# A change to a kernel

A Trainium2 kernel in raw Bass. Each change is traced through the code before it is run; then its result is given, and at the end why.

## The inputs

From the reference program:

~~~python
D_MODEL = 1024
BATCH = 1
SEQ = 256
DEPTH = 2
HEAD_DIM = 64
EPS = 1e-6
DA_HEADS = 4
DA_QK = HEAD_DIM
DA_V = 2 * HEAD_DIM
DA_WIDTH = DA_HEADS * DA_V
Q_BLOCK = 128
ROPE_THETA = 500000.0
ROT_DIM = HEAD_DIM // 4
SC_WIDTH = 256
SC_GROUPS = 4
CONV_W = 3
GLA_HEADS = 4
GLA_DK = 32
GLA_DV = 64
GLA_KW = GLA_HEADS * GLA_DK
GLA_VW = GLA_HEADS * GLA_DV
GLA_GATE_RANK = 16
GLA_GATE_TEMP = 16.0
GLA_CHUNK = 64
MIX_WIDTH = DA_WIDTH + SC_WIDTH + GLA_VW
IN_SIZES = (DA_HEADS * 2 * DA_QK, DA_HEADS * 2 * DA_QK, DA_WIDTH,
            SC_WIDTH, SC_WIDTH, SC_WIDTH,
            GLA_KW, GLA_KW, GLA_VW, GLA_VW, GLA_GATE_RANK)
IN_WIDTH = 3088
PEER_HEADS = 8
PEER_NKEYS = 128
PEER_EXPERTS = PEER_NKEYS * PEER_NKEYS
PEER_HALF = 128
PEER_QDIM = 2 * PEER_HALF
PEER_TOPK = 16
PEER_TOKEN_BLOCK = 128
N_MIXERS = 2
N_ATTN_LAYERS = (DEPTH + 1) // 2
N_RET_LAYERS = DEPTH // 2
NORM_EPS = 1e-6
N_NORMS = 6
D_FF = 2816
DILATED_GROUPS = ((128, 1), (512, 4), (2048, 16))
H_A = 16
def setup_inputs(seed=0):
    out = dict(first_inputs(seed))
    for name, value in second_inputs(seed + 1).items():
        if name != "x":
            out[name + "_2"] = value
    return out
def setup_inputs(seed=0):
    import zlib
    import numpy as np
    out = dict(_drawn_inputs(seed))
    spreads = {}
    factors = {'gla_norm': 3.687, 'norm_ffn': 3.923}
    for name, (base, spread) in spreads.items():
        noise = np.random.default_rng([zlib.crc32(name.encode()), seed]).standard_normal(out[name].shape)
        drawn = base * np.exp(spread * noise) if base else spread * noise
        out[name] = __import__('jax').numpy.asarray(drawn.astype(out[name].dtype))
    for name, factor in factors.items():
        out[name] = (out[name] * factor).astype(out[name].dtype)
    return out
~~~

## The kernel

This version passes the check below. Parts that the changes do not touch are left out, as marked.

~~~python
import concourse.bass as bass
from concourse import mybir
from concourse.alu_op_type import AluOpType as ALU
from contextlib import ExitStack, contextmanager
import math
import numpy as np
f32 = mybir.dt.float32
u32 = mybir.dt.uint32
i32 = mybir.dt.int32
ACT = mybir.ActivationFunctionType
AX = mybir.AxisListType.X
P = 128
SEQ = 256
NT = SEQ // P
D = 1024
KD = D // P
DEPTH = 2
EPS = 1e-6
QH = 4
QK = 64
COL_Q, COL_K, COL_V, COL_B, COL_C, COL_H, COL_GQ, COL_GK, COL_GV, COL_GR, COL_LR = (
# ... lines 22 to 43 left out
RH = 4
RV = 2048
CH = 512
SLOT = KD * CH
C_ID, C_MASK, C_SEL, C_BD, C_IOTA, C_INV = 0, 128, 384, 388, 644, 660
# ... lines 49 to 89 left out
    def at(self):
        v = self.n
        for reg, per in self.turns:
            v = reg * per + v
        return v
    def add(self, k=1):
        self.n += k
        return self.at()
    def one(self):
        self.n += 1
        return 1
# ... lines 101 to 103 left out
        before = {t: t.n for t in counted}
# ... lines 105 to 120 left out
def program(nc, a, out, scratch, plan):
    ctx = ExitStack()
    with ctx:
        def sb(name, shape, dt=f32):
            return ctx.enter_context(nc.sbuf_tensor(name, shape, dt))
        def sem(name):
            return ctx.enter_context(nc.semaphore(name))
        x = sb("x", [P, NT, D])
        xn = sb("xn", [P, NT, D])
# ... lines 130 to 134 left out
        ident = tab[:, C_ID:C_ID + P]
# ... lines 136 to 139 left out
        st = sb("st", [P, 64])
        junk = sb("junk", [P, D])
# ... lines 142 to 216 left out
        ptmp = part(2, CH, at=0)
# ... lines 218 to 243 left out
        xnflat = xn[:, :, :].rearrange("p t n -> p (t n)")
# ... lines 245 to 247 left out
        pb = ctx.enter_context(nc.psum_tensor("pb", [P, 8, CH], f32))
        pflat = pb[:, :, :].rearrange("p b n -> p (b n)")
        filled = [sem("bank_filled_for_act"), sem("bank_filled_for_dve")]
        took = [sem("bank_taken_by_act"), sem("bank_taken_by_dve")]
# ... lines 252 to 256 left out
        grow_ready = [sem("gains_ready_0"), sem("gains_ready_1")]
        onehot_ready, toep_stored, rtab_ready = sem("onehot_ready"), sem("bias_rows_stored"), sem("ret_tables_ready")
        dve_pe, act_pe = sem("dve_wrote_for_pe"), sem("act_wrote_for_pe")
        dve_act, act_dve = sem("dve_wrote_for_act"), sem("act_wrote_for_dve")
        dve_pool, pool_dve = sem("dve_wrote_for_pool"), sem("pool_wrote_for_dve")
        pool_act, act_pool = sem("pool_wrote_for_act"), sem("act_wrote_for_pool")
        pe_dve, pe_act = sem("pe_summed_for_dve"), sem("pe_summed_for_act")
        pool_set = sem("pool_set_constants")
        own_dve, own_act, own_pool = sem("own_dve"), sem("own_act"), sem("own_pool")
# ... lines 266 to 281 left out
        for stage, n in plan:
# ... lines 283 to 291 left out
        for l in range(DEPTH):
# ... lines 293 to 303 left out
            for b in range(2):
                params.append((a["conv_w"][l][:, b * P:(b + 1) * P].rearrange("j p -> p j"), convw[:, l, b, :]))
        PAR = 16 * len(params)
        @block.tensor
        def _(pe):
            given = [Tally(), Tally()]
            from_dve, from_act = Tally(), Tally()
            filledw = [Tally(), Tally()]
            slot, spent = [0], [1]
            def ring(e):
                return pb[:, 4 + e + 2 * ((given[e].n - 1) % 2), :]
# ... lines 315 to 321 left out
            def chunk_natural(src, readers, banks=None, first=True, last=True):
                s = next_slot()
                pe.wait_ge(w_ready[s], filledw[s].add(16))
                wk = w[:, s, :].rearrange("p (k n) -> p k n", k=KD)
                for t in range(NT):
                    if banks is None:
                        pe.wait_ge(took[readers[t]], given[readers[t]].add(1))
                        o = ring(readers[t])
                    else:
                        o = pb[:, banks[t], :]
                    for k in range(KD):
                        ins = nc.tensor.matmul(o, src[:, k, t * P:(t + 1) * P], wk[:, k, :],
                                               start=first and k == 0, stop=last and k == KD - 1)
                        if t == 0 and k == 0:
                            release(ins)
                    if banks is None:
# ... lines 338 to 340 left out
            def chunk_transposed(readers=(0, 1)):
                s = next_slot()
                pe.wait_ge(w_ready[s], filledw[s].add(16))
                wk = w[:, s, :].rearrange("p (k n) -> p k n", k=KD)
                for m in range(CH // P):
                    e = readers[m % 2]
                    pe.wait_ge(took[e], given[e].add(1))
                    o = ring(e)
                    for k in range(KD):
                        ins = nc.tensor.matmul(o[:, 0:SEQ], wk[:, k, m * P:(m + 1) * P], hT[:, k, :],
                                               start=k == 0, stop=k == KD - 1)
# ... lines 352 to 356 left out
            sums, filledwd = Tally(), [Tally(), Tally()]
            def transpose_into(e, ins_):
                pe.wait_ge(took[e], given[e].add(1))
                o = ring(e)
                for j, tile in enumerate(ins_):
# ... lines 362 to 371 stand in the diff
                natural_to_hT(xn)
                pe.wait_ge(par_ready, PAR)
                pe.wait_ge(took[1], given[1].add(1))
                o = ring(1)
                for k in range(KD):
                    ins = nc.tensor.matmul(o[0:RANK, 0:SEQ], wtail[:, L, k, :], hT[:, k, :],
                                           start=k == 0, stop=k == KD - 1)
# ... lines 379 to 386 left out
                o = ring(1)
                nc.tensor.matmul(o[:, 0:SEQ], gatew[0:RANK, L, :], lrT[0:RANK, :],
                                 start=True, stop=True).then_inc(filled[1], 1)
                cols = [COL_GQ, COL_GK] + [COL_Q + P * b for b in range(4)] + [COL_K + P * b for b in range(4)]
                cols += [COL_B, COL_B + P, COL_C, COL_C + P]
                for n in range(7):
                    if n == 1:
                        pe.wait_ge(dve_pe, from_dve.add(1))
                    transpose_into(n % 2, [proj[:, t, cols[2 * n + b]:cols[2 * n + b] + P]
# ... lines 396 to 399 left out
                def scores(u):
# ... lines 401 to 403 left out
                    elif maps.n:
                        maps.add(2)
                    for m in range(2):
                        r = slice(m * QK, (m + 1) * QK)
                        ins = nc.tensor.matmul(pb[:, 2 + m, 0:(t + 1) * P],
# ... lines 409 to 413 left out
                pe.wait_ge(dve_pe, from_dve.add(1))
                transpose_into(0, [kd[:, t * P:(t + 1) * P] for t in range(NT)])
                for u, (t, h) in enumerate(ATT_UNITS):
                    pe.wait_ge(dve_pe, from_dve.add(1))
# ... lines 418 to 422 left out
                    o = ring(1)
# ... lines 424 to 428 left out
                    if u in GLA_CONTRACTIONS:
                        c = GLA_CONTRACTIONS[u]
                        if c % 2 == 0:
                            pe.wait_ge(dve_pe, from_dve.add(1))
# ... lines 433 to 450 left out
                pe.wait_ge(act_pe, from_act.add(NT))
# ... lines 452 to 469 left out
                pe.wait_ge(dve_pe, from_dve.add(1))
# ... lines 471 to 511 left out
            def swiglu():
# ... lines 513 to 528 left out
                def down(j, free_w=True, last=False):
                    s = j % 2
                    pe.wait_ge(wd_ready[s], filledwd[s].add(16))
                    pe.wait_ge(dve_pe, from_dve.add(2))
# ... lines 533 to 558 left out
            def dilated():
# ... lines 560 to 587 left out
                for u, (h, t) in enumerate(units):
                    pe.wait_ge(act_pe, from_act.add(1))
# ... lines 590 to 609 left out
            def retention():
# ... lines 611 to 620 left out
                pe.wait_ge(dve_pe, from_dve.add(1))
                for h in range(RH):
                    pe.wait_ge(took[1], given[1].add(1))
                    o = ring(1)
# ... lines 625 to 630 left out
                    pe.wait_ge(dve_pe, from_dve.add(1))
                    for d, t in ((0, 0), (0, 1), (1, 0), (1, 1)):
                        js = range(t + 1) if d == 0 else range(t, NT)
                        for j in js:
                            ins = nc.tensor.matmul(pb[:, 2 * d + t, :], rp[:, h % 2, 2 * d + j, t * P:(t + 1) * P],
                                                   rg[:, j, h * CH:(h + 1) * CH],
                                                   start=j == js[0], stop=j == js[-1])
                        ins.then_inc(pe_dve, sums.one())
                pe.wait_ge(dve_pe, from_dve.add(2))
                for r, dst in enumerate((hT, xn)):
                    for c in range(KD // 2):
                        base = RV + r * D + 2 * c * P
# ... lines 643 to 646 left out
                xnT = xn[:, :, :].rearrange("p t n -> p (t n)").rearrange("p (k s) -> p k s", k=KD)
                for r, src in enumerate((hT, xnT)):
                    for c in range(2):
                        ins = chunk_natural(src, None, banks=(c, 2 + c), first=r == 0, last=r == 1)
                ins.then_inc(pe_dve, sums.one())
                mark.setdefault("sums", []).append(sums.n)
# ... lines 653 to 656 left out
            pe.wait_ge(dve_pe, from_dve.add(1))
            for stage, L in plan:
                {"mixer": mixer, "experts": experts}[stage](L) if stage in ("mixer", "experts") else \
                    {"swiglu": swiglu, "dilated": dilated, "retention": retention, "final": lambda: None}[stage]()
        @block.vector
        def _(dve):
# ... lines 663 to 665 left out
            from_act, from_pool, from_pe = Tally(), Tally(), Tally()
            norms, cell = [0], [0]
            def bank():
                return pb[:, 5 + 2 * ((got.n - 1) % 2), :]
            def told():
                cell[0] = (cell[0] + 1) % 4
                return V.tensor_copy(cells[:, cell[0]:cell[0] + 1], tab[:, 0:1])
            def gains_row():
                n = norms[0]
                norms[0] += 1
# ... lines 676 to 685 stand in the diff
                for t in range(NT):
                    ins = V.scalar_tensor_tensor(out=(xn if dst is None else dst)[:, t, :], in0=x[:, t, :],
                                                 scalar=st[:, 4 + t:5 + t], in1=g, op0=ALU.mult, op1=ALU.mult)
                    if signal:
                        ins.then_inc(dve_pe, 1)
                    else:
                        ins.then_inc(own_dve, own.one())
                        dve.wait_ge(own_dve, own.at())
            def hT_banks():
                for c in (1, 3):
                    dve.wait_ge(filled[1], got.add(1))
                    V.tensor_copy(hT[:, 2 * c:2 * c + 2, :], two(bank())).then_inc(took[1], 1)
# ... lines 698 to 722 stand in the diff
                dve.wait_ge(own_dve, own.at())
                inv = tab[:, C_INV:C_INV + ROT]
                for t in range(NT):
                    V.tensor_scalar(trig[:, 2, t, :], inv, posf[:, t:t + 1], None, ALU.mult).then_inc(own_dve, own.one())
# ... lines 727 to 740 left out
                told().then_inc(dve_act, 1)
                dve.wait_ge(act_dve, from_act.add(1))
                V.tensor_scalar(trig[:, 5], trig[:, 4], -1.0, math.pi / 2, ALU.mult, ALU.add).then_inc(dve_act, 1)
                dve.wait_ge(act_dve, from_act.add(1))
            def mixer(L):
                lam_init = 0.8 - 0.6 * math.exp(-0.3 * L)
                def scores(u):
# ... lines 748 to 751 left out
                    for m in range(2):
                        V.tensor_tensor(s[:, m, :], pb[:, 2 + m, 0:k], mask2[:, SEQ - k:SEQ],
# ... lines 754 to 756 left out
                    V.reduce_max(st[:, c:c + 2], s, AX).then_inc(own_dve, own.one())
                    dve.wait_ge(own_dve, own.at())
                    V.tensor_scalar(st[:, c + 2:c + 4], st[:, c:c + 2], -QK ** -0.5, None,
                                    ALU.mult).then_inc(dve_act, 1)
                sel = tab[:, C_SEL:C_SEL + GH].unsqueeze(1)
                def differences(t):
# ... lines 763 to 765 left out
                    V.tensor_tensor(M[:, t], bi, bj, ALU.subtract).then_inc(dve_pool, 1)
                norm()
# ... lines 768 to 772 left out
                with turns(dve, 3, {got: 2}) as i:
                    for s in range(2):
                        dve.wait_ge(filled[1], got.add(1))
                        V.tensor_copy(proj[:, 1, bass.ds(i * 2 * CH + s * CH, CH)], bank()).then_inc(took[1], 1)
# ... lines 777 to 780 left out
                V.tensor_scalar(lg[:], zg[:], 0.0, None, ALU.min).then_inc(dve_act, 1)
                qk = proj[:, :, 0:2 * CH].rearrange("p t (b e) -> p t b e", b=16)
# ... lines 783 to 796 left out
                told().then_inc(dve_pe, 1)
# ... lines 798 to 800 left out
                for m in range(2):
                    V.tensor_tensor_reduce(out=junk[:, m * QK:(m + 1) * QK], in0=lamrow[:, L, 2 * m, :],
                                                in1=lamrow[:, L, 2 * m + 1, :], scale=1.0, scalar=0.0,
                                                op0=ALU.mult, op1=ALU.add, accum_out=st[:, 16 + m:17 + m]).then_inc(own_dve, own.one())
                dve.wait_ge(own_dve, own.at())
                told().then_inc(dve_act, 1)
                dve.wait_ge(act_dve, from_act.add(1))
# ... lines 808 to 825 left out
                told().then_inc(dve_act, 1)
                dve.wait_ge(act_dve, from_act.add(1))
                V.tensor_tensor(st[:, 22:23], st[:, 21:22], st[:, 20:21], ALU.subtract).then_inc(own_dve, own.one())
                dve.wait_ge(own_dve, own.at())
                V.tensor_scalar(st[:, 23:24], st[:, 22:23], lam_init, None, ALU.subtract).then_inc(own_dve, own.one())
# ... lines 831 to 835 left out
                dve.wait_ge(act_dve, from_act.add(1))
# ... lines 837 to 846 left out
                told().then_inc(dve_pe, 1)
                for u, (t, h) in enumerate(ATT_UNITS):
                    dve.wait_ge(act_dve, from_act.add(1))
                    k = (t + 1) * P
                    c = 36 + 2 * (u % 3)
                    V.reciprocal(st[:, 42:44], st[:, c:c + 2]).then_inc(own_dve, own.one())
                    dve.wait_ge(own_dve, own.at())
                    V.tensor_scalar(st[:, 44:45], st[:, 43:44], st[:, 23:24], None, ALU.mult).then_inc(own_dve, own.one())
# ... lines 855 to 857 left out
                    V.scalar_tensor_tensor(out=aN[:, u % 2, 0:k], in0=sS[:, u % 3, 1, 0:k], scalar=st[:, 44:45],
                                           in1=sS[:, u % 3, 0, 0:k], op0=ALU.mult,
                                           op1=ALU.add).then_inc(dve_pe, 1)
# ... lines 861 to 866 left out
                    if u in GLA_PRODUCTS:
# ... lines 868 to 870 left out
                        V.tensor_tensor(M[:, g], M[:, g], kj.broadcast_to([P, 4, SUB, SUB]),
                                        ALU.mult).then_inc(dve_pe, 1)
# ... lines 873 to 911 left out
                V.reduce_sum(st[:, 40:48], sq.rearrange("p (b e) -> p b e", b=8), AX).then_inc(own_dve, own.one())
                dve.wait_ge(own_dve, own.at())
                V.tensor_scalar(st[:, 40:48], st[:, 40:48], 1.0 / P, EPS, ALU.mult, ALU.add).then_inc(own_dve, own.one())
# ... lines 915 to 917 left out
                V.reduce_sum(st[:, 48:56], sq[:, 0:2 * SEQ].rearrange("p (b e) -> p b e", b=8), AX).then_inc(own_dve, own.one())
                dve.wait_ge(own_dve, own.at())
                V.tensor_scalar(st[:, 48:56], st[:, 48:56], 1.0 / GDV, EPS, ALU.mult, ALU.add).then_inc(dve_pool, 1)
                dve.wait_ge(pool_dve, from_pool.add(1))
                V.tensor_scalar(junk[:, 0:P], gainrow[:, L, :], 1.0 - lam_init, None, ALU.mult).then_inc(own_dve, own.one())
# ... lines 923 to 926 left out
                V.tensor_tensor(oda8, oda8, st[:, 40:48].unsqueeze(2).broadcast_to([P, 8, P]), ALU.mult).then_inc(own_dve, own.one())
                V.tensor_tensor(og8, og8, st[:, 48:56].unsqueeze(2).broadcast_to([P, 8, GDV]), ALU.mult).then_inc(own_dve, own.one())
                dve.wait_ge(own_dve, own.at())
                V.tensor_tensor(oda8, oda8, junk[:, 0:P].unsqueeze(1).broadcast_to([P, 8, P]), ALU.mult).then_inc(own_dve, own.one())
                V.tensor_tensor(og8, og8, glarow[:, L, :].unsqueeze(1).broadcast_to([P, 8, GDV]), ALU.mult).then_inc(own_dve, own.one())
                dve.wait_ge(own_dve, own.at())
                V.tensor_tensor(og8, og8, sg8, ALU.mult).then_inc(dve_pe, 1)
# ... lines 934 to 941 left out
            def experts(L):
# ... lines 943 to 946 left out
                def route(s, j, used_v):
# ... lines 948 to 1010 left out
                    V.tensor_scalar(eid[:, j, :], eidf[:], float(L * NKEY * NKEY), None,
                                    ALU.add).then_inc(dve_pool, 1)
                junks = (junk[:], junk2[:])
                def dots(j):
                    for k in range(TOPK):
                        dve.wait_ge(u_ready[k % RING], urows[k % RING].add(16))
                        dve.wait_ge(u_used, used.at() + k - 1 + RING)
                        V.tensor_tensor_reduce(out=junks[k % 2], in0=urow[:, k % RING, :], in1=xcur[:], scale=1.0,
                                               scalar=0.0, op0=ALU.mult, op1=ALU.add,
                                               accum_out=hdot[:, j, k:k + 1]).then_inc(u_used, 1)
                    used.add(TOPK)
                    dve.wait_ge(u_used, used.at() + RING)
                    V.tensor_copy(rsm[:, j, 3:4], rsm[:, j, 0:1]).then_inc(dve_act, 1)
                    dve.wait_ge(act_dve, from_act.add(1))
                    V.reciprocal(rsm[:, j, 2:3], rsm[:, j, 1:2]).then_inc(own_dve, own.one())
                    dve.wait_ge(own_dve, own.at())
                    V.scalar_tensor_tensor(out=wgt[:, j, :], in0=gel[:, j, :], scalar=rsm[:, j, 2:3],
                                           in1=gex[:, j, :], op0=ALU.mult, op1=ALU.mult).then_inc(dve_act, 1)
# ... lines 1029 to 1049 left out
                for t in range(NT):
                    for h in range(2):
                        s = slice(h * CH, (h + 1) * CH)
                        V.tensor_tensor(x[:, t, s], pb[:, 2 * t + h, :], x[:, t, s], ALU.add).then_inc(own_dve, own.one())
# ... lines 1054 to 1056 left out
            def swiglu():
                norm()
                hT_banks()
                def hidden(j):
                    for m in range(2):
                        dve.wait_ge(act_dve, from_act.add(1))
                        V.tensor_tensor(ffh[:, j % 2, m, :], ffs[:, j % 2, m, :],
                                        pb[:, 4 + 2 * (j % 2) + m, SEQ:2 * SEQ], ALU.mult).then_inc(dve_pe, 1)
# ... lines 1065 to 1070 left out
            def dilated():
# ... lines 1072 to 1075 left out
                for g in range(NG):
                    dve.wait_ge(filled[1], got.add(1))
                    V.tensor_copy(xnflat[0:AH, g * TOEPW:(g + 1) * TOEPW], bank()[0:AH, :]).then_inc(took[1], 1)
                with turns(dve, NG, {got: 10}) as g:
                    for dst, c0 in ((qT2, 0), (qT2, 4), (kT2, 0), (kT2, 4)):
                        for m in (1, 3):
                            dve.wait_ge(filled[1], got.add(1))
                            V.tensor_copy(dst[:, bass.ds(g * KD + c0 + m, 1), :], bank()[:, 0:SEQ].unsqueeze(1)).then_inc(took[1], 1)
                    for c in range(2):
                        dve.wait_ge(filled[1], got.add(1))
                        V.tensor_copy(v2[:, 1, bass.ds(g * D + c * CH, CH)], bank()).then_inc(took[1], 1)
                units = [(h, t) for h in range(AH) for t in range(NT)]
                def scores(u):
# ... lines 1089 to 1099 left out
                    V.reduce_max(st[:, c:c + 1], s.rearrange("p g k -> p (g k)"), AX).then_inc(own_dve, own.one())
                    dve.wait_ge(own_dve, own.at())
                    V.tensor_scalar(st[:, c + 4:c + 5], st[:, c:c + 1], -1.0, None, ALU.mult).then_inc(dve_act, 1)
# ... lines 1103 to 1105 left out
                for u, (h, t) in enumerate(units):
# ... lines 1107 to 1109 left out
                    V.reciprocal(r, st[:, 24 + u % 3:25 + u % 3]).then_inc(own_dve, own.one())
# ... lines 1111 to 1116 left out
                told().then_inc(dve_pe, NT)
# ... lines 1118 to 1120 left out
            def retention():
# ... lines 1122 to 1124 left out
                dve.wait_ge(act_dve, from_act.add(1))
                V.tensor_scalar(dlg[:, 2, :], dlg[:, 1, :], -1.0, 1.0, ALU.mult, ALU.add).then_inc(own_dve, own.one())
                dve.wait_ge(own_dve, own.at())
                told().then_inc(dve_act, 1)
# ... lines 1129 to 1136 left out
                dve.wait_ge(act_dve, from_act.add(1))
# ... lines 1138 to 1143 left out
                V.tensor_scalar(dlg[:, 6, :], dlg[:, 5, :], -1.0, None, ALU.mult).then_inc(dve_act, 1)
# ... lines 1145 to 1150 left out
                told().then_inc(dve_pool, 1)
# ... lines 1152 to 1162 left out
                with turns(dve, 6, {got: 2}) as i:
                    for s in range(2):
                        dve.wait_ge(filled[1], got.add(1))
                        V.tensor_copy(rg[:, 1, bass.ds(i * 2 * CH + s * CH, CH)], bank()).then_inc(took[1], 1)
                dve.wait_ge(took[0], mark["vg"] + 2)
                dve.wait_ge(took[1], got.at() + 2)
                told().then_inc(dve_act, 1)
                dve.wait_ge(pool_dve, from_pool.add(1))
                told().then_inc(dve_pe, 1)
                for h in range(RH):
                    dve.wait_ge(pool_dve, from_pool.add(1))
# ... lines 1174 to 1183 left out
                    told().then_inc(dve_act, 1)
                    if h:
                        dve.wait_ge(act_dve, from_act.add(4))
                        combine(h - 1)
                    told().then_inc(dve_pe, 1)
                    for n in range(4):
                        dve.wait_ge(pe_dve, from_pe.add(1))
                        V.bn_stats(bns[:, n, :], pb[:, n, :]).then_inc(own_dve, own.one())
# ... lines 1192 to 1195 left out
                    V.tensor_scalar(st[:, 2:6], mv[:, :, 1], EPS, None, ALU.add).then_inc(dve_pool, 1)
                    dve.wait_ge(pool_dve, from_pool.add(1))
                    V.scalar_tensor_tensor(out=st[:, 12:16], in0=mv[:, :, 0], scalar=-1.0, in1=st[:, 8:12],
                                           op0=ALU.mult, op1=ALU.mult).then_inc(dve_act, 1)
                dve.wait_ge(act_dve, from_act.add(4))
                combine(RH - 1)
                told().then_inc(dve_pe, NT)
# ... lines 1203 to 1208 left out
            xnT = xn[:, :, :].rearrange("p t n -> p (t n)").rearrange("p (k s) -> p k s", k=KD)
            def combine(h):
                for t in range(NT):
                    f = rg[:, t, RV + h * CH:RV + (h + 1) * CH]
                    g = rg[:, t, 2 * RV + h * CH:2 * RV + (h + 1) * CH]
# ... lines 1214 to 1221 left out
            V.memset(ones[:], 1.0).then_inc(dve_pe, 1)
            dve.wait_ge(tab_ready, 16)
            dve.wait_ge(x_ready, 16)
            for stage, L in plan:
                if stage == "mixer":
                    mixer(L)
                elif stage == "experts":
                    experts(L)
                elif stage == "final":
                    norm(x, signal=False)
                else:
                    {"swiglu": swiglu, "dilated": dilated, "retention": retention}[stage]()
            told().then_inc(x_done, 1)
        @block.scalar
        def _(act):
# ... lines 1237 to 1239 left out
            from_dve, from_pool, from_pe, diags = Tally(), Tally(), Tally(), Tally()
            posts = [0]
            def bank():
                return pb[:, 4 + 2 * ((got.n - 1) % 2), :]
            def two(b):
                return b.rearrange("p (a s) -> p a s", a=2)
            def hT_banks(dst):
# ... lines 1247 to 1257 stand in the diff
                A.activation(trig[:, 1], trig[:, 2], ACT.Sin)
                A.activation(trig[:, 4], trig[:, 2], ACT.Abs).then_inc(act_dve, 1)
# ... lines 1260 to 1265 stand in the diff
                with turns(act, 3, {got: 2}) as i:
                    for s in range(2):
                        act.wait_ge(filled[0], got.add(1))
                        A.activation(proj[:, 0, bass.ds(i * 2 * CH + s * CH, CH)], bank(), ACT.Copy).then_inc(took[0], 1)
                act.wait_ge(dve_act, from_dve.add(1))
# ... lines 1271 to 1274 left out
                A.activation(qb[:], qb[:], ACT.Exp, scale=-1.0).then_inc(own_act, own.one())
                act.wait_ge(own_act, own.at())
                A.activation(qb[:], qb[:], ACT.Ln, bias=1.0).then_inc(act_dve, 1)
# ... lines 1278 to 1280 left out
                act.wait_ge(dve_act, from_dve.add(1))
                A.activation(st[:, 20:22], st[:, 16:18], ACT.Exp).then_inc(act_dve, 1)
                act.wait_ge(dve_act, from_dve.add(1))
                for c in range(NCH):
                    s = slice(c * CHUNK, (c + 1) * CHUNK)
                    A.activation(kd[:, s], cb[:, s], ACT.Exp, bias=cb[:, (c + 1) * CHUNK - 1:(c + 1) * CHUNK], scale=-1.0)
                A.activation(mid[:, :, :, :], mid[:, :, :, :], ACT.Exp)
                A.activation(eb[:], cb[:], ACT.Exp).then_inc(act_dve, 1)
                def exponentials(u):
                    t, h = ATT_UNITS[u]
                    k = (t + 1) * P
                    act.wait_ge(dve_act, from_dve.add(1))
                    for m in range(2):
                        c = 26 + 4 * (u % 3) + m
                        o = 36 + 2 * (u % 3) + m
                        ins = A.activation(sS[:, u % 3, m, 0:k], sS[:, u % 3, m, 0:k], ACT.Exp,
                                           bias=st[:, c:c + 1], scale=QK ** -0.5, accum_out=st[:, o:o + 1])
                    ins.then_inc(act_dve, 1)
                def weights(t):
                    act.wait_ge(pe_act, from_pe.add(1))
                    o = pb[:, t, 0:CHUNK * GH].rearrange("p (i h) -> p h i", h=GH)
                    for r in (slice(0, SUB), slice(CHUNK, CHUNK + SUB)):
# ... lines 1303 to 1308 left out
                for u, (t, h) in enumerate(ATT_UNITS):
# ... lines 1310 to 1314 left out
                    if u in GLA_EXPONENTIALS:
                        act.wait_ge(pool_act, from_pool.add(1))
                        g = GLA_EXPONENTIALS[u]
                        A.activation(M[:, g], M[:, g], ACT.Exp).then_inc(decays_ready, 1)
                    if u in GLA_WEIGHTS:
                        weights(GLA_WEIGHTS[u])
                act.wait_ge(filled[0], got.add(1))
                A.activation(hT[:, 0:2, :], two(bank()), ACT.Copy).then_inc(took[0], 1)
# ... lines 1323 to 1328 stand in the diff
                for c in range(4):
                    for b in range(4):
                        act.wait_ge(filled[0], got.add(1))
                        A.activation(pq[:, b, :], bank()[:, 0:SEQ], ACT.Copy).then_inc(took[0], 1)
                    for t in range(NT):
# ... lines 1334 to 1337 left out
                with turns(act, NT * 2, {from_dve: 8, diags: 4 * TOPK}):
                    for j in range(4):
                        act.wait_ge(dve_act, from_dve.add(1))
                        A.activation(gel[:, j, :], hdot[:, j, :], ACT.Gelu)
                        A.activation(gex[:, j, :], csc[:, j, :], ACT.Exp, bias=rsm[:, j, 0:1],
                                     accum_out=rsm[:, j, 1:2]).then_inc(act_dve, 1)
                        act.wait_ge(dve_act, from_dve.add(1))
                        for k in range(TOPK):
                            act.wait_ge(v_used, diags.add(1) + 4 * TOPK + 4)
# ... lines 1347 to 1352 stand in the diff
                        act.wait_ge(pe_act, from_pe.add(1))
                        A.activation(ffs[:, j % 2, m, :], pb[:, 4 + 2 * (j % 2) + m, 0:SEQ],
                                     ACT.Silu).then_inc(act_dve, 1)
                gates(0)
                with turns(act, (NPIECE - 1) // 2, {from_pe: 4}):
# ... lines 1358 to 1360 left out
            def dilated():
                def load_bias(h):
                    act.wait_ge(scores_read, NT * (h - 1))
                    act.dma_start(bias[:, h % 2, :, :], window(h)).then_inc(bias_ready[h % 2], 16)
                act.dma_start(onehot[0:NBUCKET + 1, :], a["bucket_onehot"]).then_inc(onehot_ready, 16)
# ... lines 1366 to 1371 stand in the diff
                        for m in (0, 2):
                            act.wait_ge(filled[0], got.add(1))
                            A.activation(dst[:, bass.ds(g * KD + c0 + m, 1), :], bank()[:, 0:SEQ].unsqueeze(1), ACT.Copy).then_inc(took[0], 1)
                    for c in range(2):
                        act.wait_ge(filled[0], got.add(1))
                        A.activation(v2[:, 0, bass.ds(g * D + c * CH, CH)], bank(), ACT.Copy).then_inc(took[0], 1)
                for u in range(AH * NT):
                    h, t = divmod(u, NT)
                    act.wait_ge(dve_act, from_dve.add(1))
                    s = ssc[:, u % 3].rearrange("p g k -> p (g k)")
                    A.activation(s, s, ACT.Exp, bias=st[:, 20 + u % 3:21 + u % 3],
                                 accum_out=st[:, 24 + u % 3:25 + u % 3]).then_inc(act_pe, 1)
                    if t == 0 and 0 < h < AH - 1:
                        load_bias(h + 1)
                    act.wait_ge(filled[0], got.add(1))
                    A.activation(pT2[:, 0:4, :], bank().rearrange("p (j q) -> p j q", j=4), ACT.Copy).then_inc(took[0], 1)
# ... lines 1388 to 1393 stand in the diff
                act.wait_ge(dve_act, from_dve.add(1))
                A.activation(dlg[:, 5, :], dlg[:, 2, :], ACT.Ln).then_inc(act_dve, 1)
                act.wait_ge(dve_act, from_dve.add(1))
                for dst, c0 in ((rq, 0), (rq, 4), (rk, 0), (rk, 4)):
                    for m in (0, 2):
                        act.wait_ge(filled[0], got.add(1))
                        A.activation(dst[:, c0 + m, :], bank()[:, 0:SEQ], ACT.Copy).then_inc(took[0], 1)
                def decays(h):
                    d = dec[:, :, :].rearrange("p a s -> p (a s)")
                    for b, col in ((0, R_RELF), (1, R_RELB)):
                        ins = A.activation(d[:, b * CH:(b + 1) * CH], rtab[:, col:col + CH], ACT.Exp,
                                           scale=dlg[:, 6, b * RH + h:b * RH + h + 1])
                    ins.then_inc(act_pool, 1)
                decays(0)
                with turns(act, 6, {got: 2}) as i:
                    for s in range(2):
                        act.wait_ge(filled[0], got.add(1))
                        A.activation(rg[:, 0, bass.ds(i * 2 * CH + s * CH, CH)], bank(), ACT.Copy).then_inc(took[0], 1)
                act.wait_ge(dve_act, from_dve.add(1))
# ... lines 1413 to 1415 left out
                for h in range(RH):
                    act.wait_ge(dve_act, from_dve.add(1))
                    if h + 1 < RH:
                        decays(h + 1)
                    act.wait_ge(dve_act, from_dve.add(1))
                    for n in range(4):
                        A.activation(rn[:, n, :], pb[:, n, :], ACT.Identity, bias=st[:, 12 + n:13 + n],
                                     scale=st[:, 8 + n:9 + n]).then_inc(act_dve, 1)
                hT_banks(hT)
                hT_banks(xnT)
                squares()
            act.sem_inc(took[0], 2)
            with nc.allow_non_contiguous_dma(reason="columns of small parameters"):
                for src, dst in params:
                    act.dma_start(dst, src, allow_slow_non_contiguous=True).then_inc(par_ready, 16)
# ... lines 1431 to 1437 stand in the diff
            G = nc.gpsimd
            own = Tally()
            from_dve, from_act = Tally(), Tally()
            us, vs = Tally(), Tally()
            rows = [0]
# ... lines 1443 to 1447 left out
            def root(dst, src, n):
                G.tensor_tensor(dst, src, mhalf[:, 0:n], ALU.pow).then_inc(pool_dve, 1)
            def norm():
                pool.wait_ge(dve_pool, from_dve.add(1))
                root(st[:, 4:6], st[:, 2:4], NT)
                load_gains()
            def mixer(L):
                norm()
                for t in range(NT):
                    pool.wait_ge(dve_pool, from_dve.add(1))
                    G.affine_select(out=M[:, t], in_=M[:, t], compare_op=ALU.is_ge, fill=masked, base=0,
                                    pattern=[[0, 4], [1, SUB], [-1, SUB]], channel_multiplier=0).then_inc(pool_act, 1)
                pool.wait_ge(dve_pool, from_dve.add(1))
                root(st[:, 40:56], st[:, 40:56], 16)
            def experts(L):
                norm()
                table_u = a["peer_u"].rearrange("l e d -> (l e) d")
                table_v = a["peer_v"].rearrange("l e d -> (l e) d")
                counts = {from_dve: 4, us: 4 * TOPK, vs: 4 * TOPK}
                with turns(pool, NT * 2, counts):
                    for j in range(4):
                        pool.wait_ge(dve_pool, from_dve.add(1))
# ... lines 1470 to 1484 left out
            def dilated():
                norm()
                pool.wait_ge(took[1], mark["bias"] + 2)
                pool.dma_start(scratch, xnflat[0:AH, 0:NG * TOEPW]).then_inc(toep_stored, 16)
# ... lines 1489 to 1491 left out
                norm()
            def retention():
                norm()
                pool.wait_ge(dve_pool, from_dve.add(1))
# ... lines 1496 to 1504 left out
                G.tensor_tensor(k4[:, 1], rtk[:, 2], rtk[:, 3], ALU.add).then_inc(pool_dve, 1)
                pool.wait_ge(own_pool, own.at())
                for h in range(RH):
                    pool.wait_ge(act_pool, from_act.add(1))
                    d = dec[:, :, :].rearrange("p a s -> p (a s)")
                    G.tensor_tensor(d[:, 0:CH], d[:, 0:CH], rtab[:, R_MF:R_MF + CH], ALU.mult).then_inc(own_pool, own.one())
                    G.tensor_tensor(d[:, CH:2 * CH], d[:, CH:2 * CH], rtab[:, R_MB:R_MB + CH], ALU.mult).then_inc(pool_dve, 1)
                    pool.wait_ge(dve_pool, from_dve.add(1))
# ... lines 1513 to 1532 left out
        def _(sp):
            slot, fills, downs = [0], [Tally(), Tally()], [Tally(), Tally()]
            def fill(parts):
# ... lines 1536 to 1540 left out
                for off, n, src in parts:
                    dst = w[:, s, off:off + n].rearrange("p (k n) -> p k n", k=src.shape[1])
                    sp.dma_start(dst, src).then_inc(w_ready[s], 16)
# ... lines 1544 to 1628 left out
~~~

## The check

Each version is built for the chip and then run in the instruction-level simulator with its race detector on. The run must end, and the outputs must be finite and agree with the reference within bounds. A version can fail by a data race, a semaphore race, a deadlock, NaN or inf, wrong values, a read of memory that it has not written, or a refusal by the build. The simulator fills memory that was never written with NaN and refuses most reads of bytes that still belong to an earlier tile. The race detector takes semaphore waits and drains, with what follows from them, as order. Queue order serves between TensorE's matmuls and transposes, except in the row-tile case below; on another engine it does not order a compute instruction's write after an earlier compute instruction's read, whatever the distance. It also counts as data races, when nothing orders them, two engines on one PSUM bank and 32-partition quadrant, reads included; two matmuls from different row tiles of one tiling mode into one bank and quadrant; and two Pool instructions in which different Q7 cores both read or both write the same 16 partitions, the cores being counted from each operand's start partition. A wait on an engine's compute instruction covers its earlier compute instructions. Most reads of SBUF or PSUM bytes last written under another tensor's name are refused, padding included.

## Change 1, to the kernel above

~~~diff
--- before.py
+++ after.py
@@ -362,10 +362,17 @@
                     ins = nc.tensor.transpose(o[:, j * P:(j + 1) * P], tile, ident)
                 ins.then_inc(filled[e], 1)
             def natural_to_hT(src):
-                pe.wait_ge(dve_pe, from_dve.add(NT))
+                banks = []
                 for c in range(KD // 2):
-                    transpose_into(c % 2, [src[:, t, (2 * c + b) * P:(2 * c + b + 1) * P]
-                                           for b in range(2) for t in range(NT)])
+                    pe.wait_ge(took[c % 2], given[c % 2].add(1))
+                    banks.append(ring(c % 2))
+                for t in range(NT):
+                    pe.wait_ge(dve_pe, from_dve.add(1))
+                    for b in range(KD):
+                        j = b % 2 * NT + t
+                        ins = nc.tensor.transpose(banks[b // 2][:, j * P:(j + 1) * P], src[:, t, b * P:(b + 1) * P], ident)
+                        if t == NT - 1 and b % 2:
+                            ins.then_inc(filled[b // 2 % 2], 1)
                 pe.wait_ge(took[0], given[0].at() + 2)
                 pe.wait_ge(took[1], given[1].at() + 2)
             def mixer(L):
@@ -676,10 +683,13 @@
                 dve.wait_ge(grow_ready[n % 2], 16 * (n // 2 + 1))
                 return grow[:, n % 2, :]
             def norm(dst=None, signal=True):
-                for t in range(NT):
-                    V.tensor_tensor_reduce(out=xn[:, t, :], in0=x[:, t, :], in1=x[:, t, :], scale=1.0, scalar=0.0,
-                                                op0=ALU.mult, op1=ALU.add, accum_out=st[:, t:t + 1]).then_inc(own_dve, own.one())
-                dve.wait_ge(own_dve, own.at())
+                if not x_told[0]:
+                    told().then_inc(dve_act, 1)
+                x_told[0] = False
+                V.tensor_tensor_reduce(out=xn[:, 1, :], in0=x[:, 1, :], in1=x[:, 1, :], scale=1.0, scalar=0.0,
+                                       op0=ALU.mult, op1=ALU.add, accum_out=st[:, 1:2]).then_inc(own_dve, own.one())
+                dve.wait_ge(own_dve, own.at())
+                dve.wait_ge(act_dve, from_act.add(1))
                 V.tensor_scalar(st[:, 2:4], st[:, 0:2], 1.0 / D, EPS, ALU.mult, ALU.add).then_inc(dve_pool, 1)
                 g = gains_row()
                 dve.wait_ge(pool_dve, from_pool.add(1))
@@ -698,25 +708,28 @@
             def two(b):
                 return b.rearrange("p (a s) -> p a s", a=2)
             def post_norm(factor):
-                dve.wait_ge(act_dve, from_act.add(1))
-                V.tensor_tensor(st[:, 12:14], st[:, 8:12].rearrange("p (t h) -> p t h", t=2)[:, :, 0],
-                                     st[:, 8:12].rearrange("p (t h) -> p t h", t=2)[:, :, 1], ALU.add).then_inc(own_dve, own.one())
-                dve.wait_ge(own_dve, own.at())
-                V.tensor_scalar(st[:, 2:4], st[:, 12:14], 1.0 / D, EPS, ALU.mult, ALU.add).then_inc(dve_pool, 1)
                 g = gains_row()
-                dve.wait_ge(pool_dve, from_pool.add(1))
                 for t in range(NT):
                     for h in range(2):
                         cols = slice(h * CH, (h + 1) * CH)
-                        V.scalar_tensor_tensor(out=ptmp[:, h, :], in0=pb[:, 2 * t + h, :],
-                                                    scalar=st[:, 4 + t:5 + t], in1=g[:, cols],
-                                                    op0=ALU.mult, op1=ALU.mult).then_inc(own_dve, own.one())
-                    dve.wait_ge(own_dve, own.at())
-                    for h in range(2):
-                        cols = slice(h * CH, (h + 1) * CH)
-                        V.scalar_tensor_tensor(out=x[:, t, cols], in0=ptmp[:, h, :], scalar=factor,
-                                                    in1=x[:, t, cols], op0=ALU.mult, op1=ALU.add).then_inc(own_dve, own.one())
-                    dve.wait_ge(own_dve, own.at())
+                        V.scalar_tensor_tensor(out=xn[:, t, cols], in0=pb[:, 2 * t + h, :], scalar=factor,
+                                               in1=g[:, cols], op0=ALU.mult, op1=ALU.mult).then_inc(own_dve, own.one())
+                dve.wait_ge(act_dve, from_act.add(1))
+                halves = st[:, 8:12].rearrange("p (t h) -> p t h", t=2)
+                V.tensor_tensor(st[:, 12:14], halves[:, :, 0], halves[:, :, 1], ALU.add).then_inc(own_dve, own.one())
+                dve.wait_ge(own_dve, own.at())
+                V.tensor_scalar(st[:, 2:4], st[:, 12:14], 1.0 / D, EPS, ALU.mult, ALU.add).then_inc(dve_pool, 1)
+                dve.wait_ge(pool_dve, from_pool.add(1))
+                for t in range(NT):
+                    ins = V.scalar_tensor_tensor(out=x[:, t, :], in0=xn[:, t, :], scalar=st[:, 4 + t:5 + t],
+                                                 in1=x[:, t, :], op0=ALU.mult, op1=ALU.add)
+                    if t == 0:
+                        ins.then_inc(dve_act, 1)
+                    else:
+                        ins.then_inc(own_dve, own.one())
+                dve.wait_ge(own_dve, own.at())
+                x_told[0] = True
+            x_told = [False]
             def rotation_tables():
                 dve.wait_ge(par_ready, PAR)
                 V.tensor_copy(posf[:], posi[:]).then_inc(own_dve, own.one())
@@ -1247,11 +1260,15 @@
                 for c in (0, 2):
                     act.wait_ge(filled[0], got.add(1))
                     A.activation(dst[:, 2 * c:2 * c + 2, :], two(bank()), ACT.Copy).then_inc(took[0], 1)
+            rest = [junk[:, 0:CH], junk[:, CH:D], ptmp[:, 0, :], ptmp[:, 1, :]]
+            def norm():
+                act.wait_ge(dve_act, from_dve.add(1))
+                A.activation(xn[:, 0, :], x[:, 0, :], ACT.Square, accum_out=st[:, 0:1]).then_inc(act_dve, 1)
             def squares():
                 act.wait_ge(pe_dve, mark["sums"][posts[0]])
                 posts[0] += 1
                 for b in range(4):
-                    ins = A.activation(xnflat[:, b * CH:(b + 1) * CH], pb[:, b, :], ACT.Square, accum_out=st[:, 8 + b:9 + b])
+                    ins = A.activation(rest[b], pb[:, b, :], ACT.Square, accum_out=st[:, 8 + b:9 + b])
                 ins.then_inc(act_dve, 1)
             def rotation_tables():
                 act.wait_ge(dve_act, from_dve.add(1))
@@ -1260,6 +1277,7 @@
                 act.wait_ge(dve_act, from_dve.add(1))
                 A.activation(trig[:, 0], trig[:, 5], ACT.Sin).then_inc(act_dve, 1)
             def mixer(L):
+                norm()
                 hT_banks(hT)
                 if L == 0:
                     rotation_tables()
@@ -1323,6 +1341,7 @@
                 act.wait_ge(filled[0], got.add(1))
                 A.activation(hT[:, 6:8, :], two(bank()), ACT.Copy).then_inc(took[0], 1)
             def experts(L):
+                norm()
                 hT_banks(hT)
                 act.wait_ge(filled[0], got.add(1))
                 A.activation(keyT[:], bank()[:, 0:2 * P].rearrange("p (a d) -> p a d", a=2), ACT.Copy).then_inc(took[0], 1)
@@ -1347,6 +1366,7 @@
                             A.activation(diag[:, k % 4, :], ident, ACT.Copy,
                                          scale=wgt[:, j, k:k + 1]).then_inc(diag_ready, 1)
             def swiglu():
+                norm()
                 hT_banks(hT)
                 def gates(j):
                     for m in range(2):
@@ -1366,6 +1386,7 @@
                 with nc.allow_non_contiguous_dma(reason="a small transposed table"):
                     act.dma_start(buckets[0:NBUCKET, :], a["rel_bias_2"].rearrange("h b -> b h"),
                                   allow_slow_non_contiguous=True).then_inc(onehot_ready, 16)
+                norm()
                 hT_banks(hT)
                 with turns(act, NG, {got: 10}) as g:
                     for dst, c0 in ((qT2, 0), (qT2, 4), (kT2, 0), (kT2, 4)):
@@ -1388,6 +1409,7 @@
                 hT_banks(hT)
                 squares()
             def retention():
+                norm()
                 hT_banks(hT)
                 act.wait_ge(rtab_ready, 32)
                 A.activation(dlg[:, 1, :], dlg[:, 0, :], ACT.Exp).then_inc(act_dve, 1)
@@ -1431,7 +1453,9 @@
             for stage, L in plan:
                 if stage in ("mixer", "experts"):
                     {"mixer": mixer, "experts": experts}[stage](L)
-                elif stage != "final":
+                elif stage == "final":
+                    norm()
+                else:
                     {"swiglu": swiglu, "dilated": dilated, "retention": retention}[stage]()
         @block.gpsimd
         def _(pool):
~~~

### Trace

1. Inventory of the hunks.
- `natural_to_hT`: takes four ring banks up front, then waits `dve_pe` once per t; touches `took`, `given`, `filled`, PSUM banks 4 to 7.
- DVE `norm`: the t = 0 square sum leaves DVE; adds `told()` on `dve_act`, flag `x_told`, and a wait on `act_dve`.
- DVE `post_norm`: products from `pb` banks 0 to 3 go to `xn` before the `act_dve` wait; the x update is one instruction per t, with t = 0 incrementing `dve_act`.
- ACT: new `norm` (reads `x[:, 0, :]`, writes `xn[:, 0, :]` and `st[:, 0:1]`); `squares` writes `junk` and `ptmp` instead of `xnflat`.
- ACT stages: a `norm()` call in mixer, experts, swiglu, dilated, retention and final.

2. Does the bank choice in `natural_to_hT` still match the readers? `ring(e)` gives `4 + e + 2 * ((given - 1) % 2)`. With both tallies at 0, c = 0 takes bank 4 (given[0] = 1), c = 1 bank 5, c = 2 bank 6, c = 3 bank 7, all distinct. DVE's `bank()` is `5 + 2 * ...` and ACT's is `4 + 2 * ...`, the same sequence.
The transposes: t = 0, b = 0 goes to j = 0 of bank 4; t = 0, b = 5 goes to j = 2 of bank 6; t = 1, b = 7 goes to j = 3 of bank 7. The old list ran b outer, t inner, so j = 2b + t as now. Increments come at t = 1 with b = 1, 3, 5, 7, hitting `filled[0]`, `filled[1]`, `filled[0]`, `filled[1]`. Each follows every write to its bank on the same queue.

3. Can the four waits up front block? For c = 2 the wait is `took[0]` at 2, met by the initial `act.sem_inc(took[0], 2)`; DVE's matching start is in lines left out, but the closing waits `given[1].at() + 2` show that the same offset is used there. Later the four waits only need earlier fills to have been drained, and earlier fills do not depend on this call. No cycle appears.

4. Is the half-step wait sound? `norm` increments `dve_pe` once after `xn[:, 0, :]` and once after `xn[:, 1, :]`, so the t = 0 transposes read only the finished half while DVE writes the other. Callers that signal with `told().then_inc(dve_pe, NT)` supply both counts at once. In total the tally still rises by NT.

5. DVE `norm` and ACT `norm`: does each ACT wait have one increment? On the first mixer `x_told[0]` is False, so `told().then_inc(dve_act, 1)` runs after `dve.wait_ge(x_ready, 16)`; ACT waits 1, squares, and increments `act_dve`; DVE waits `from_act.add(1)`. One for one. After a `post_norm` the flag is True and the t = 0 x update has supplied the increment. `x_told` is bound before any stage is called, since the stage calls stand at the end of the block.
The ACT instruction reads and writes SBUF with an fp32 accumulator output, which the engine takes. `st[:, 0:1]` is written by ACT and `st[:, 1:2]` by DVE before `V.tensor_scalar(st[:, 2:4], st[:, 0:2], ...)`, which follows waits on both.

6. Is ACT's early square after `post_norm` ordered? The increment sits on the instruction that writes `x[:, 0, :]` and last reads `xn[:, 0, :]`. ACT then reads that x half and overwrites that xn half. The t = 1 update touches only the other halves. This closes.

7. Now `post_norm` itself. DVE first runs, for t and h in 0, 1:
`V.scalar_tensor_tensor(out=xn[:, t, cols], in0=pb[:, 2 * t + h, :], scalar=factor, in1=g[:, cols], ...)`.
This reads banks 0, 1, 2, 3 on all 128 partitions. Only `gains_row()` precedes it, which waits for a gains DMA (`grow_ready`). `dve.wait_ge(act_dve, from_act.add(1))` now stands after all four reads.

8. Who else touches banks 0 to 3 then? ACT `squares`: `act.wait_ge(pe_dve, mark["sums"][posts[0]])`, then for b = 0..3 `A.activation(rest[b], pb[:, b, :], ACT.Square, accum_out=st[:, 8 + b:9 + b])`, then `act_dve` + 1. Its only entry condition is PE's sum count. It does not wait for DVE's products; the product instructions increment only `own_dve`, which ACT does not wait on in `squares`.

9. Could some unseen line put one side first? The call sites of `post_norm` (for example lines 934 to 941) are left out. A wait there on `pe_dve` would order the DVE reads after the matmuls, but that is the same event that releases ACT, so it orders nothing between the two readers. A wait there on the squares' completion would have to use the `act_dve` count that the printed wait consumes afterwards, since `squares` increments it once on its last instruction. On ACT's side `squares` is printed whole, and a DVE increment issued before `post_norm` precedes the products. So neither order exists: for bank 0, DVE's t = 0, h = 0 read and ACT's b = 0 read are concurrent; likewise banks 1, 2 and 3.

10. Does read against read count? The PSUM page of the Trainium skill says that two different engines on one bank and 32-partition quadrant collide, ScalarE-read with VectorE-read included, that the hardware does not arbitrate, and that colliding readers mostly get wrong data. The check likewise counts reads. The removed code was ordered, because the `act_dve` wait stood ahead of the first `pb` read. If the hidden call site has no `pe_dve` wait at all, DVE's reads would also be unordered with the matmuls; that would be the same class of fault.

11. The remaining places, briefly. The new `xn` destination no longer meets ACT's squares, since those go to `junk` and `ptmp`. In retention PE reads `xnT` inside `xn` for the last sums; whether DVE's overwrite follows it depends on the same hidden wait. `ptmp` aliases a shared area and is only written here, so no stale name is read. The final stage's ACT `norm()` pairs with `norm(x, signal=False)`; DVE's write of `x[:, 0]` follows its `act_dve` wait, so ACT's read is done.

12. Weighing. Semaphore counts balance, no cycle is seen, and the arithmetic is unchanged but for the order of the multiplications: now factor times y times gain, then the per-row scale, then the add. The one fault shown by printed lines is the unordered pair of readers on banks 0 to 3, present in every `post_norm`, first at the end of the layer 0 mixer. It does not depend on the schedule, as no wait joins the two sides. The forecast is that the race detector reports a PSUM bank conflict between ACT's Square and DVE's product.

Verdict before the run: it fails with a data race (chance of passing: 4 in 100).

### Result

The version failed with a data race.

~~~text
PsumBankConflict: PSUM bank conflict (core 0): DVE READ(pb) and the earlier Activation READ(pb) both use PSUM bank 0, partitions 0-31, and nothing orders them: the earlier instruction is Activation instruction #807 and engine DVE is only synchronized with Activation instructions through #806.
Prior Instruction I-10827 : ACT Activation wait:S[pe_summed_for_dve]>=19 out=[dt.float32@junk_set:[[1024, 128], [1, 512]], dt.float32@st_set+8:[[64, 128], [1, 1]]] in=[dt.float32@pb_set:[[4096, 128], [1, 512]], 0, 1, 0] func=ActivationFunctionType.Square 
Current Instruction I-8793 : DVE TensorScalarPtr wait:S[gains_ready_0]>=64 out=[dt.float32@xn_set:[[2048, 128], [1, 512]]] in=[dt.float32@pb_set:[[4096, 128], [1, 512]], 0.5, dt.float32@grow_set:[[2048, 128], [1, 512]]] op0=AluOpType.mult reverse0=False op1=AluOpType.mult reverse1=False apply_transpose=False is_tensor_scalar_addr=False is_scalar_tensor_tensor=True is_tensor_tensor_scan=False negate_second_output=False  update:S[own_dve]++1
~~~

## Trying a fix

Step 9 found this fault: Activation #807 is `squares` reading bank 0 after `pe_summed_for_dve`>=19, while the DVE product behind `gains_ready_0`>=64 is synchronized only through #806. Restoring `post_norm`'s `act_dve` wait ahead of its reads orders all four banks without another semaphore.

~~~diff
--- before.py
+++ after.py
@@ -709,4 +709,5 @@
                 return b.rearrange("p (a s) -> p a s", a=2)
             def post_norm(factor):
+                dve.wait_ge(act_dve, from_act.add(1))
                 g = gains_row()
                 for t in range(NT):
@@ -715,5 +716,4 @@
                         V.scalar_tensor_tensor(out=xn[:, t, cols], in0=pb[:, 2 * t + h, :], scalar=factor,
                                                in1=g[:, cols], op0=ALU.mult, op1=ALU.mult).then_inc(own_dve, own.one())
-                dve.wait_ge(act_dve, from_act.add(1))
                 halves = st[:, 8:12].rearrange("p (t h) -> p t h", t=2)
                 V.tensor_tensor(st[:, 12:14], halves[:, :, 0], halves[:, :, 1], ALU.add).then_inc(own_dve, own.one())
~~~

The count stays one per `post_norm`, and ACT's last square now precedes every DVE product. ACT itself waited for PE's sums, so PE's bank writes and its reads of `xn` are covered too. ACT needs nothing from the products, so no cycle forms. The remaining risk is a fault hidden so far, in the shared `ptmp` area or in the early `x_told` handshake; their printed orders look closed, so passing is likely. Chance of passing: 86 in 100.

The patched version passed the check.

The run confirms that the patched version passes; it was not run on a chip. It cures the fault but adds more order than needed: DVE's product on bank 0 now also waits for ACT's Square of bank 3, so the overlap of products with squares of other banks is given up. The products still precede the row-scale request on `dve_pool`. No other printed place needs mending, and no hunk was tested alone.

## Why change 1 failed

The rule that decides the case comes from the stated check and the PSUM page of the Trainium skill: two engines on one bank and 32-partition quadrant conflict, reads included. Before the change, `post_norm` opened with its `act_dve` wait, so all four squares preceded the first product. By the page a chip is harmed if the reads overlap: it raises `PSUM_COLLISION`, and colliding readers mostly get wrong data (this kernel: not run on a chip).

The trace in hindsight. Steps 7 to 10 decided it.

Step 12 is false in "first at the end of the layer 0 mixer". ACT's printed `mixer` ends with the `hT[:, 6:8, :]` copy and goes straight to `def experts`, with no `squares()`. The message has `gains_ready_0` at 64, and 16 * (n // 2 + 1) = 64 with n even gives n = 6, the seventh gains row.

Step 9 rested on left-out call sites; the result settles that no wait there ordered the pair. Its example was wrong too: lines 934 to 941 end DVE's `mixer`, and as ACT's `mixer` ends with no `squares()`, no `post_norm` there would have a partner.

Step 11 left open whether the overwrite of `xn` follows PE's last sums. The message does not answer for the failing version; in the patched version the `act_dve` wait at the head of `post_norm` follows squares that waited for those sums.

To carry over. When a PSUM access moves ahead of a semaphore wait, list every read or write by another engine in the same bank and 32-partition quadrant, and find what orders each pair, since two unordered reads there also conflict.
